# A change to a kernel

A Trainium2 kernel in Tile. Each change is traced through the code before it is run; then its result is given, and at the end why.

## The inputs

From the reference program:

~~~python
D_MODEL = 1024
BATCH = 1
SEQ = 1024
DEPTH = 1
HEAD_DIM = 64
NA_HEADS = 8
NA_WIDTH = NA_HEADS * HEAD_DIM
NA_KH = 8
NA_KW = 16
GRID_W = 64
SWA_Q_HEADS = 8
SWA_KV_HEADS = 2
SWA_WIDTH = SWA_Q_HEADS * HEAD_DIM
SWA_KV_WIDTH = SWA_KV_HEADS * HEAD_DIM
SWA_WINDOW = 128
SWA_BLOCK = 128
ROPE_THETA = 10000.0
MIX_WIDTH = NA_WIDTH + SWA_WIDTH
LN_EPS = 1e-5
MASK_VALUE = -1e30
SECTION_WIDTHS = (NA_WIDTH, NA_WIDTH, NA_WIDTH, NA_WIDTH, SWA_WIDTH, SWA_KV_WIDTH, SWA_KV_WIDTH, SWA_WIDTH)
IN_WIDTH = sum(SECTION_WIDTHS)
SPLIT_POINTS = tuple(sum(SECTION_WIDTHS[:i + 1]) for i in range(len(SECTION_WIDTHS) - 1))
DEEPNORM_ALPHA = (2.0 * DEPTH) ** 0.25
DEEPNORM_BETA = (8.0 * DEPTH) ** -0.25
kernel_name = "hymba_natten_swa_deepnorm_encoder"
_drawn_inputs = setup_inputs
def setup_inputs(seed: int = 0) -> dict:
    key = jax.random.key(seed)
    k_x, k_in, k_rpb, k_sink, k_out, k_g, k_b = jax.random.split(key, 7)
    x = jax.random.normal(k_x, (BATCH, SEQ, D_MODEL), jnp.float32)
    col_scale = jnp.concatenate([
        jnp.ones((2 * NA_WIDTH,), jnp.float32),
        jnp.full((NA_WIDTH,), DEEPNORM_BETA, jnp.float32),
        jnp.ones((NA_WIDTH + SWA_WIDTH + SWA_KV_WIDTH,), jnp.float32),
        jnp.full((SWA_KV_WIDTH,), DEEPNORM_BETA, jnp.float32),
        jnp.ones((SWA_WIDTH,), jnp.float32),
    ])
    w_in = jax.random.normal(k_in, (DEPTH, D_MODEL, IN_WIDTH), jnp.float32) * (D_MODEL ** -0.5) * col_scale
    rel_pos_bias = 0.02 * jax.random.normal(k_rpb, (DEPTH, NA_HEADS, 2 * NA_KH - 1, 2 * NA_KW - 1), jnp.float32)
    sink_logits = 0.5 * jax.random.normal(k_sink, (DEPTH, SWA_Q_HEADS), jnp.float32)
    w_out = jax.random.normal(k_out, (DEPTH, MIX_WIDTH, D_MODEL), jnp.float32) * (MIX_WIDTH ** -0.5) * DEEPNORM_BETA
    ln_gain = 1.0 + 0.02 * jax.random.normal(k_g, (DEPTH, D_MODEL), jnp.float32)
    ln_bias = 0.02 * jax.random.normal(k_b, (DEPTH, D_MODEL), jnp.float32)
    return {"x": x, "w_in": w_in, "rel_pos_bias": rel_pos_bias, "sink_logits": sink_logits,
            "w_out": w_out, "ln_gain": ln_gain, "ln_bias": ln_bias}
def setup_inputs(seed=0):
    import zlib
    import numpy as np
    out = dict(_drawn_inputs(seed))
    spreads = {}
    factors = {'rel_pos_bias': 64.0, 'sink_logits': 64.0, 'ln_gain': 7.316, 'ln_bias': 7.415}
    for name, (base, spread) in spreads.items():
        noise = np.random.default_rng([zlib.crc32(name.encode()), seed]).standard_normal(out[name].shape)
        drawn = base * np.exp(spread * noise) if base else spread * noise
        out[name] = __import__('jax').numpy.asarray(drawn.astype(out[name].dtype))
    for name, factor in factors.items():
        out[name] = (out[name] * factor).astype(out[name].dtype)
    return out
~~~

## The kernel

This version passes the check below.

~~~python
from contextlib import ExitStack
import concourse.bass as bass
import concourse.tile as tile
from concourse import mybir
from concourse.masks import make_identity
F32 = mybir.dt.float32
F32R = mybir.dt.float32r
F16 = mybir.dt.float16
I32 = mybir.dt.int32
AF = mybir.ActivationFunctionType
ALU = mybir.AluOpType
S = 1024
D = 1024
HD = 64
GW = 64
ROWS = 16
KT = D // 128
ALPHA = 2.0 ** 0.25
EPS = 1e-5
NEG = -1e30
PSCALE = 2.0 ** 14
LTT, LPP, BP, BH, BR, ND, NA, NX, F1 = 1, 5, 2, 7, 3, 1, 1, 4, 0.2
NSPLIT, NP = 4, 2
ORDER = ["zb0", "z0", "zb1", "kb", "qb0", "z1", "qb1", "zb2", "qb2", "k0", "qb3", "zb3", "q0", "k1", "q1",
         "k2", "q2", "z2", "k3", "q3", "z3"]
NPRO = 6
FILL = ORDER[NPRO:]
FILL_AT = [0, 8, 17, 25, 33, 41, 49, 57, 66, 74, 81, 89, 97, 105, 112, 120, 123, 126, 128, 131, 134]
ZTAG = {"z3": "zv", "zb3": "zc", "z2": "zs"}
X1AT = 4
VA_AT = [50, 53, 56, 59]
WO_TAG = ("wr", "wr", "wr", "wh", "wl", "wh", "wl", "wh", "wl")
M_AT = [105, 112, 115]
WO_LD = [111, 112, 113, 121, 122, 123, 129, 130, 131]
WIN0 = (0, 8, 24, 40)
WINW = (24, 32, 32, 24)
NKEY = tuple(12 * w for w in WINW)
BOFF = (0, NKEY[0], NKEY[0], NKEY[0] + NKEY[1])
BTOT = 2 * (NKEY[0] + NKEY[1] + NKEY[3])
ROPE_PERM = list(range(0, 16)) + list(range(32, 48)) + list(range(16, 32)) + list(range(48, 64))
SWAP = list(range(16, 32)) + list(range(0, 16))
def hybrid_block(ctx, tc, xT, x, wt, wv, wo, bias, sink, gain, lbias, cos, sin, bmask, out):
    nc = tc.nc
    PS = bass.MemoryType.PSUM
    const = ctx.enter_context(tc.tile_pool(name="const", bufs=1))
    big = ctx.enter_context(tc.tile_pool(name="big", bufs=32))
    wp = ctx.enter_context(tc.tile_pool(name="wp", bufs=3))
    zp = ctx.enter_context(tc.tile_pool(name="zp", bufs=1))
    dram = ctx.enter_context(tc.tile_pool(name="dram", bufs=1, space=bass.MemoryType.DRAM))
    ps2 = ctx.enter_context(tc.tile_pool(name="ps2", bufs=2, space=PS))
    ps1 = ctx.enter_context(tc.tile_pool(name="ps1", bufs=1, space=PS))
    def bank(tag):
        bufs = {"pj": 2, "s": 3, "t": 2, "ot": 1}[tag]
        return (ps1 if bufs == 1 else ps2).tile([128, 512], F32, tag=tag, name=f"ps_{tag}", bufs=bufs)
    vd = dram.tile([4, S, 256], F16, name="vd")
    vwin = [dram.tile([4, ROWS, WINW[b] * 256], F16, name=f"vwin{b}") for b in range(4)]
    def half_tile(name):
        return big.tile([128, 512], F32R, tag="big", name=name)
    xh, xl = {}, {}
    for half in range(2):
        for k in range(KT):
            xh[half, k] = half_tile(f"xh{half}{k}")
            xl[half, k] = half_tile(f"xl{half}{k}")
    zt = {}
    def zslot(name, tag="z"):
        return zp.tile([128, S], F32, tag=tag, name=name, bufs=5 if tag == "z" else 1)
    identf = const.tile([128, 128], F32, name="identf")
    make_identity(nc, identf)
    vb = zp.tile([128, 8, 2, 2, HD], F16, tag="zv", name="vb", bufs=1)
    vsc = const.tile([128, 6], F32, name="vsc")
    vsch = const.tile([128, 6], F32, name="vsch")
    bm = const.tile([128, 384], F32, name="bm")
    sk = const.tile([128, 8], F32, name="sk")
    nsk = const.tile([128, 8], F32, name="nsk")
    raws, parts, tiles = {}, {}, {}
    def stk(kind):
        if kind == "q":
            return tiles["kq"].tile([128, S], F32R, tag="qs", name="qs", bufs=4)
        return tiles["kq"].tile([128, S], F32R, tag="ks", name="ks", bufs=8)
    ENG = ("act", "dve", "pool", "sp")
    queues = {e: [] for e in ENG}
    clock = {"step": None}
    class Op:
        def __init__(self, eng, fn, deps, prio):
            self.eng, self.fn, self.deps, self.step = eng, fn, [d for d in deps if d is not None], None
            self.prio, self.born, self.lag = prio, clock["step"], 2 if eng == "sp" else 0
        def emit(self):
            self.fn()
            self.step = -1 if clock["step"] is None else clock["step"]
    def enq(eng, fn, *deps, prio=1):
        op = Op(eng, fn, deps, prio)
        if clock["step"] is None:
            op.emit()
        else:
            queues[eng].append(op)
        return op
    def pop(eng, n):
        q = queues[eng]
        ready = [op for op in q if all(d.step is not None and d.step + d.lag < clock["step"] for d in op.deps)]
        for op in sorted(ready, key=lambda op: op.prio)[:n]:
            q.remove(op)
            op.emit()
    def need(*ops):
        for op in ops:
            if op.step is None:
                need(*op.deps)
                queues[op.eng].remove(op)
                op.emit()
    NH = 2 * len(ORDER)
    def w_load(m):
        if m < NH:
            raw = wp.tile([128, 4, 128], F32, tag="wr", name=f"wr{m}", bufs=3)
            nc.sync.dma_start(raw, wt[m // 2, m % 2])
            raws[m] = raw
    def w_split(m):
        if m >= NH:
            return
        def hi():
            h = wp.tile([128, 4, 128], F32R, tag="wh", name=f"wh{m}")
            l = wp.tile([128, 4, 128], F32R, tag="wl", name=f"wl{m}")
            parts[m] = (h, l)
            nc.scalar.copy(h, raws[m])
        def lo():
            h, l = parts[m]
            nc.gpsimd.tensor_sub(l, raws.pop(m), h.bitcast(F32))
        o = enq("act", hi, load_ops.get(("w", m)))
        o = enq("pool", lo, o)
        w_ops[m] = o
        load_ops["w", m + 3] = enq("sp", lambda: w_load(m + 3), o)
    w_ops, stk_ops, load_ops = {}, {}, {}
    stks = {}
    def split_q(p, half, src, dep=None):
        sl = slice(512 * half, 512 * half + 512)
        grid = not isinstance(p, str)
        ops = []
        def aps(j):
            if ("q", p, j) not in stks:
                stks["q", p, j] = stk("q")
            t = stks["q", p, j]
            a, o = slice(64 * j, 64 * j + 64), slice(64 - 64 * j, 128 - 64 * j)
            if grid:
                hi, lo = (t[r, sl].rearrange("p (b r c) -> p r b c", b=4, r=8) for r in (a, o))
                return hi, lo, src[a].rearrange("p (r b c) -> p r b c", b=4, r=8)
            return t[a, sl], t[o, sl], src[a]
        def hi(j):
            h, l, v = aps(j)
            nc.scalar.copy(h, v)
        def lo(j):
            h, l, v = aps(j)
            nc.vector.tensor_sub(l, v, h.bitcast(F32))
        prio = 0 if dep is None else 1
        for j in range(2):
            o = enq("act", lambda j=j: hi(j), dep, prio=prio)
            ops.append(enq("dve", lambda j=j: lo(j), o, prio=prio))
        stk_ops.setdefault(p, []).extend(ops)
        return ops
    def split_k(p, half, src, dep=None):
        sl = slice(512 * half, 512 * half + 512)
        ops, dup = [], []
        def aps(j):
            if ("kh", p, j) not in stks:
                stks["kh", p, j] = stk("kh")
                stks["kl", p, j] = stk("kl")
            return (stks["kh", p, j], stks["kl", p, j],
                    slice(64 * j, 64 * j + 64), slice(64 - 64 * j, 128 - 64 * j))
        def hi(j):
            h, l, a, o = aps(j)
            nc.scalar.activation(h[a, sl], src[a], AF.Copy, scale=0.125)
        def lo(j):
            h, l, a, o = aps(j)
            nc.vector.scalar_tensor_tensor(l[a, sl], src[a], 0.125, h[a, sl].bitcast(F32),
                                           op0=ALU.mult, op1=ALU.subtract)
        def dup_(j, w):
            h, l, a, o = aps(j)
            t = (h, l)[w]
            nc.gpsimd.tensor_copy(t[o, sl], t[a, sl])
        prio = 0 if dep is None else 1
        for j in range(2):
            o1 = enq("act", lambda j=j: hi(j), dep, prio=prio)
            o2 = enq("dve", lambda j=j: lo(j), o1, prio=prio)
            ops.append(o2)
            dup.append(enq("pool", lambda j=j: dup_(j, 0), o1))
            dup.append(enq("pool", lambda j=j: dup_(j, 1), o2))
        stk_ops.setdefault(p, []).extend(dup)
        return ops
    def rope(ps, half):
        live = clock["step"] is not None
        sl = slice(512 * half, 512 * half + 512)
        eng, mul = ("pool", nc.gpsimd) if live else ("dve", nc.vector)
        raw = tiles["ap"].tile([128, 512], F32, tag="va", name="rp_raw", bufs=5)
        sw = tiles["ap"].tile([128, 512], F32, tag="va", name="rp_sw", bufs=5)
        o1 = enq("act", lambda: nc.scalar.copy(raw, ps), prio=0)
        o2 = enq("dve", lambda: nc.vector.stream_shuffle(sw, raw, SWAP), o1)
        o3 = enq(eng, lambda: mul.tensor_mul(raw, raw, tiles["cos"][:, sl]), o2)
        o4 = enq(eng, lambda: mul.tensor_mul(sw, sw, tiles["sin"][:, sl]), o2)
        o5 = enq(eng, lambda: mul.tensor_add(raw, raw, sw), o3, o4)
        return raw, o1, o5
    def evac(name, half, ps):
        sl = slice(512 * half, 512 * half + 512)
        kind = name.rstrip("0123")
        p = int(name[-1]) if name[-1].isdigit() else 0
        if kind in ("kb", "qb"):
            raw, o1, o5 = rope(ps, half)
            if kind == "kb":
                split_k("b", half, raw, o5)
            else:
                split_q(f"b{p}", half, raw, o5)
            return [o1]
        if kind == "k":
            return split_k(p, half, ps)
        if kind == "q":
            return split_q(p, half, ps)
        e = 4 + p if kind == "zb" else p
        if half == 0:
            zt[e] = zslot(f"z{e}", ZTAG.get(name, "z"))
        if name in ORDER[:3]:
            nc.scalar.activation(zt[e][:, sl], ps, AF.Silu)
            return []
        o = enq("act", lambda: nc.scalar.activation(zt[e][:, sl], ps, AF.Tanh, scale=0.5), prio=0)
        o2 = enq("dve", lambda: nc.vector.scalar_tensor_tensor(
            zt[e][:, sl], zt[e][:, sl], 1.0, ps, op0=ALU.add, op1=ALU.mult), o, prio=0)
        stk_ops.setdefault(name, []).append(o2)
        return [o2]
    def z_col(e):
        c = e if e < 4 else 4 + (e - 4) // 2
        return (vsc if e in (4, 0, 5) else vsch)[:, c:c + 1]
    groups = []
    def new_group():
        if len(groups) >= 2:
            need(*groups[-2])
        return bank("pj")
    def project(name):
        n = ORDER.index(name)
        w_split(2 * n + 2)
        for half in range(2):
            ps = new_group()
            for k in range(KT):
                if k % 4 == 0:
                    need(w_ops[2 * n + k // 4])
                h, l = parts[2 * n + k // 4]
                if half == 1 and k == 4:
                    w_split(2 * n + 3)
                for i, (a, b) in enumerate(((h, xh), (h, xl), (l, xh))):
                    nc.tensor.matmul(ps, a[:, k % 4, :], b[half, k],
                                     start=(k == 0 and i == 0), stop=(k == KT - 1 and i == 2))
                    if not (k == KT - 1 and i == 2):
                        yield
            groups.append(evac(name, half, ps))
            yield
    fill = []
    def pump_all(names):
        fill.extend(project(n) for n in names)
        pump(10 ** 6)
    def pump(n):
        while n > 0 and fill:
            try:
                next(fill[0])
                n -= 1
            except StopIteration:
                fill.pop(0)
    with ExitStack() as vctx:
        vp = vctx.enter_context(tc.tile_pool(name="vp", bufs=2))
        vw = vctx.enter_context(tc.tile_pool(name="vw", bufs=1))
        wvh, wvl = [], []
        warm = vp.tile([128, 512], F16, name="warm", bufs=1)
        nc.vector.memset(warm, 0.0)
        ps = bank("ot")
        for _ in range(6):
            nc.tensor.matmul(ps, warm[:, :128], warm, start=True, stop=True)
        def load_x(half, k, cuts=(0, 512)):
            raw = vp.tile([128, 512], F32, tag="xr", name="xraw", bufs=4)
            for a, b in zip(cuts, cuts[1:]):
                nc.sync.dma_start(raw[:, a:b], xT[half, k, :, a:b])
                yield
            for a, b in zip(cuts, cuts[1:]):
                (nc.scalar.copy if len(cuts) == 2 else nc.vector.tensor_copy)(xh[half, k][:, a:b], raw[:, a:b])
                yield
            for a, b in zip(cuts, cuts[1:]):
                nc.vector.tensor_sub(xl[half, k][:, a:b], raw[:, a:b], xh[half, k][:, a:b].bitcast(F32))
                yield
        def load_wv(k, cuts=(0, 640)):
            raw = vp.tile([128, 640], F32, tag="wvr", name="wvraw", bufs=3)
            for a, b in zip(cuts, cuts[1:]):
                nc.sync.dma_start(raw[:, a:b], wv[k, :, a:b])
                yield
            h = vw.tile([128, 640], F32R, name=f"wvh{k}")
            l = vw.tile([128, 640], F32R, name=f"wvl{k}")
            wvh.append(h)
            wvl.append(l)
            for a, b in zip(cuts, cuts[1:]):
                nc.scalar.copy(h[:, a:b], raw[:, a:b])
                yield
            for a, b in zip(cuts, cuts[1:]):
                nc.vector.tensor_sub(l[:, a:b], raw[:, a:b], h[:, a:b].bitcast(F32))
                yield
        def interleave(*gens):
            gens = list(gens)
            while gens:
                gens = [g for g in gens if next(g, g) is not g]
        def v_mms(ps, t, a, k, passes=(0, 1, 2)):
            ts = slice(128 * (t % 4), 128 * (t % 4) + 128)
            cs = slice(320 * a, 320 * a + 320)
            for i in passes:
                lh, rh = ((xh, wvh), (xl, wvh), (xh, wvl))[i]
                nc.tensor.matmul(ps[:, :320], lh[t // 4, k][:, ts], rh[k][:, cs],
                                 start=(k == 0 and i == 0), stop=(k == KT - 1 and i == 2))
        v32 = [vw.tile([128, 640], F32, name=f"v32_{t}") for t in range(8)]
        vmax = vw.tile([128, 640], F32, name="vmax")
        nc.vector.memset(vmax, 0.0)
        def v_out(ps, t, a):
            cs = slice(320 * a, 320 * a + 320)
            nc.scalar.copy(v32[t][:, cs], ps[:, :320])
            nc.vector.scalar_tensor_tensor(vmax[:, cs], v32[t][:, cs], -1.0, vmax[:, cs], op0=ALU.mult, op1=ALU.max)
            nc.vector.tensor_max(vmax[:, cs], vmax[:, cs], v32[t][:, cs])
        tags = ("pj", "pj", "s", "s", "t", "t", "s", "ot")
        banks = [bank(t) for t in tags]
        with tc.manual_schedule():
            first = load_wv(0, (0, 320, 640)), load_x(0, 0, (0, 256, 512))
            for i in (0, 1, 1):
                next(first[i])
            interleave(*first)
            interleave(load_wv(1), load_x(0, 1))
            for k in range(KT):
                if k + 2 < KT:
                    interleave(load_wv(k + 2), load_x(0, k + 2))
                if k >= X1AT:
                    interleave(load_x(1, 2 * (k - X1AT)))
                    interleave(load_x(1, 2 * (k - X1AT) + 1))
                for ps in ([0], [1], [2]) if k == 0 else ([0, 1, 2],):
                    for a in range(2):
                        for t in range(4):
                            v_mms(banks[2 * t + a], t, a, k, ps)
            for m in range(3):
                w_load(m)
            w_split(0)
            w_split(1)
            for nm, src, tag in (("cos", cos, "zc"), ("sin", sin, "zs")):
                tiles[nm] = zslot(nm, tag)
                nc.sync.dma_start(tiles[nm], src)
            nc.sync.dma_start(bm, bmask)
            nc.sync.dma_start(sk, sink)
            nc.vector.tensor_scalar_mul(nsk, sk, -1.0)
            for i in range(8):
                v_out(banks[i], i // 2, i % 2)
            for i in range(8):
                ps = bank(tags[i])
                for k in range(KT):
                    v_mms(ps, 4 + i // 2, i % 2, k)
                v_out(ps, 4 + i // 2, i % 2)
        pump_all(["zb0"])
        cm = vw.tile([128, 5], F32, name="cm")
        p2 = vw.tile([128, 5], F32, name="p2")
        ss = vw.tile([128, 2, 5], F32, name="ss")
        for i0, i1 in ((0, 4), (4, 5)):
            ps = bank("s")
            for i in range(i0, i1):
                nc.tensor.transpose(ps[:, 128 * (i - i0):128 * (i - i0) + 128], vmax[:, 128 * i:128 * i + 128], identf)
            nc.vector.tensor_reduce(cm[:, i0:i1], ps[:, :128 * (i1 - i0)].rearrange("p (i c) -> p i c", c=128),
                                    axis=mybir.AxisListType.X, op=ALU.max)
        nc.vector.tensor_scalar_max(cm, cm, 2.0 ** -100)
        nc.vector.tensor_scalar(p2.bitcast(I32), cm.bitcast(I32), 0x7F800000, None, op0=ALU.bitwise_and)
        nc.vector.tensor_scalar_mul(ss[:, 1, :], p2, 2.0 ** -14)
        nc.vector.reciprocal(ss[:, 0, :], ss[:, 1, :])
        nc.vector.tensor_scalar_mul(ss[:, 1, :], ss[:, 1, :], 1.0 / PSCALE)
        scr = vw.tile([128, 640], F32, name="scr")
        for i0, i1 in ((0, 4), (4, 5)):
            ps = bank("s")
            for i in range(i0, i1):
                nc.tensor.transpose(ps[:, 128 * (i - i0):128 * (i - i0) + 128],
                                    ss[:, 0, i:i + 1].to_broadcast([128, 128]), identf)
            nc.vector.tensor_copy(scr[:, 128 * i0:128 * i1], ps[:, :128 * (i1 - i0)])
        nc.vector.tensor_copy(vsc[:, 0:4], ss[:, 1, 0:4])
        for j in range(2):
            for d in range(2):
                nc.vector.tensor_copy(vsc[64 * d:64 * d + 64, 4 + j:5 + j], ss[64 * j:64 * j + 64, 1, 4:5])
        nc.vector.tensor_scalar_mul(vsch, vsc, 0.5)
        for t in range(8):
            vt = vp.tile([128, 10, 2, HD], F16, tag="vt", name=f"vt{t}", bufs=3)
            v3 = v32[t].rearrange("p (h e) -> p h e", e=HD)
            nc.vector.tensor_mul(v32[t], v32[t], scr)
            nc.scalar.copy(vt[:, :, 0, :], v3)
            nc.vector.tensor_sub(vt[:, :, 1, :], v3, vt[:, :, 0, :])
            nc.gpsimd.tensor_scalar_mul(vb[:, t], vt[:, 8:10], 1.0)
            nc.sync.dma_start(
                vd[:, 128 * t:128 * t + 128, :].rearrange("q p e -> p q e"),
                vt[:, 0:8].rearrange("p (q h) i e -> p q (h i e)", h=2))
        for b in range(4):
            nc.sync.dma_start(vwin[b], vd.rearrange("q (r c) e -> q r (c e)", c=GW)[
                :, :, 256 * WIN0[b]:256 * (WIN0[b] + WINW[b])])
    tiles["kq"] = ctx.enter_context(tc.tile_pool(name="kq", bufs=4, reuse_waits="tile"))
    actx = ExitStack()
    ap = actx.enter_context(tc.tile_pool(name="ap", bufs=3, reuse_waits="tile"))
    tiles["ap"] = ap
    va = {}
    def gather_v(p, b):
        w = WINW[b]
        t = ap.tile([128, 4, 256], F16, tag="va", name=f"va{p}_{b}", bufs=5)
        bulk["last"] = bulk["step"]
        nc.sync.dma_start(t[:4 * w], vwin[b][p].rearrange("(g i) (c e) -> (i c) g e", g=4, e=256))
        va[p, b] = t
    def unit_list():
        us = []
        for p in range(4):
            for j in range(2):
                for i in range(8):
                    us.append(("b", p, j, i, i % 2 == 1))
        for p in range(4):
            for j in range(2):
                for b in range(4):
                    for half in range(2):
                        us.append(("a", p, j, (b, half), half == 1))
        return us
    units = unit_list()
    split = [ap.tile([128, 3, 2, 128], F16, name=f"split{i}", bufs=1) for i in range(NSPLIT)]
    sns = [ap.tile([128, 388], F32, name=f"sn{i}", bufs=1) for i in range(2)]
    for t in split:
        nc.gpsimd.memset(t, 0.0)
    LD = 4
    bulk = {"last": None, "step": None}
    st = {}
    on = {}
    def geom(u):
        g, p, j, t, _ = u
        if g == "a":
            b, half = t
            w = WINW[b]
            return NKEY[b], [4 * w] * 3
        lo, hi = max(t - 1, 0), min(t + 2, 8)
        return 128 * (hi - lo), [128] * (hi - lo)
    def stage_load(u):
        g, p, j, t, _ = u
        n, _c = geom(u)
        if g == "a":
            b, half = t
            if half == 0 and b != 2:
                bulk["last"] = clock["step"] + 1
                bt = ap.tile([128, 2, 384], F32, tag="bs", name="bias", bufs=BR)
                o = 2 * BOFF[b]
                nc.sync.dma_start(bt[:, :, :n], bias[2 * p + j, :, o:o + 2 * n].rearrange("p (h n) -> p h n", h=2))
                st["bias"] = bt
            st[u, "b"] = st["bias"][:, half, :n]
    def stage_qk(u):
        g, p, j, t, _ = u
        n, _c = geom(u)
        ps = bank("s")
        if g == "a":
            b, half = t
            q = stks["q", p, j][:, 512 * half + 128 * b:512 * half + 128 * b + 128]
            sl = [stks[w, p, j].rearrange("p (r c) -> p r c", c=GW)[
                :, 4 * half:4 * half + 12, WIN0[b]:WIN0[b] + WINW[b]] for w in ("kh", "kl")]
            bias_t = st.pop((u, "b"))
            init = 3e38
        else:
            q = stks["q", f"b{p}", j][:, 128 * t:128 * t + 128]
            lo = max(t - 1, 0) * 128
            kv = p // 2
            sl = [stks[w, "b", kv][:, lo:lo + n] for w in ("kh", "kl")]
            bias_t = bm[:, 128 if t == 0 else 0:(128 if t == 0 else 0) + n]
            h = 2 * p + j
            init = nsk[:, h:h + 1]
        nc.tensor.matmul(ps[:, :n], q, sl[0], start=True, stop=False)
        nc.tensor.matmul(ps[:, :n], q, sl[1], start=False, stop=True)
        s0 = sns[units.index(u) % 2]
        sn = s0[:, 384 - n:]
        if g == "b" and t < 2:
            nc.vector.tensor_copy(s0[:, 384:385], nsk[:, h:h + 1])
        nm = ap.tile([128, 1], F32, tag="nm", name="nm", bufs=6)
        nc.vector.tensor_tensor_reduce(sn[:, :n], ps[:, :n], bias_t, -1.0, init,
                                       op0=ALU.add, op1=ALU.min, accum_out=nm)
        st[u, "sn"] = sn
        st[u, "ps"] = ps
        st[u, "nm"] = nm
    def stage_exp(u):
        n, _c = geom(u)
        m = n + 1 if u[0] == "b" else n
        sn, nm = st.pop((u, "sn")), st.pop((u, "nm"))
        pt = st.pop((u, "ps"))
        k = units.index(u) % 4
        if k == 0:
            st["sm"] = ap.tile([128, 4], F32, tag="sm", name="sm", bufs=4)
        sm = st["sm"]
        st[units.index(u) // 4, "sm"] = sm
        nc.scalar.activation(pt[:, :m], sn[:, :m], AF.Exp, bias=nm, scale=-1.0, accum_out=sm[:, k:k + 1])
        st[u, "p"] = pt
    def stage_tr(u):
        g, p, j, t, _ = u
        n, ch = geom(u)
        pt = st.pop((u, "p"))
        c, m = ch[0], len(ch)
        hl = split[units.index(u) % NSPLIT]
        src = pt[:, :n].rearrange("p (k c) -> p k c", c=c)
        nc.scalar.activation(hl[:, :m, 0, :c], src, AF.Copy, scale=PSCALE)
        nc.vector.scalar_tensor_tensor(hl[:, :m, 1, :c], src, PSCALE, hl[:, :m, 0, :c],
                                       op0=ALU.mult, op1=ALU.subtract)
        tr = ap.tile([128, 6, 128], F16, tag="tr", name="tr", bufs=BH)
        nc.sync.dma_start(tr[:, :2 * m, :], hl[:, :m].rearrange("p k i c -> p (k i c)"), transpose=True)
        st[u, "tr"] = tr
    def quad(q):
        g, p, j, t, _ = units[4 * q]
        return g, p, j, t // 4 if g == "b" else t[0] // 2
    def stage_pv(q):
        ps = st[q, "o"] = bank("t")
        for m in range(4):
            u = units[4 * q + m]
            g, p, j, t, _ = u
            n, ch = geom(u)
            tr = st.pop((u, "tr"))
            c = ch[0]
            mms = []
            for i in range(len(ch)):
                if g == "a":
                    b, half = t
                    v = [va[p, b][:c, i + half, 128 * j + 64 * e:128 * j + 64 * e + 64] for e in range(2)]
                else:
                    v = [vb[:, max(t - 1, 0) + i, p // 2, e, :] for e in range(2)]
                ph, pl = tr[:c, 2 * i, :], tr[:c, 2 * i + 1, :]
                mms += [(ph, v[0]), (ph, v[1]), (pl, v[0])]
            for i, (a, b_) in enumerate(mms):
                nc.tensor.matmul(ps[:, HD * m:HD * m + HD], a, b_, start=(i == 0), stop=(i == len(mms) - 1))
    def stage_on(q):
        g, p, j, h = quad(q)
        ps = st.pop((q, "o"))
        ri = ap.tile([128, 4], F32, tag="ri", name="ri", bufs=4)
        nc.vector.reciprocal(ri, st.pop((q, "sm")))
        if j == 0:
            on[g, p, h] = ap.tile([128, 4, 2, HD], F32, tag="on", name="on", bufs=2)
        nc.vector.tensor_mul(on[g, p, h][:, :, j, :], ps[:, :4 * HD].rearrange("p (m e) -> p m e", e=HD),
                             ri.unsqueeze(2).to_broadcast([128, 4, HD]))
    def stage_ot(q):
        g, p, j, h = quad(q)
        if j == 0:
            return
        need(*stk_ops.get(f"zb{p}" if g == "b" else f"z{p}", ()))
        ps = bank("ot")
        o = on.pop((g, p, h))
        for i in range(4):
            nc.tensor.transpose(ps[:, 128 * i:128 * i + 128], o[:, i].rearrange("p h e -> p (h e)"), identf)
        if g == "b":
            z = zt[4 + p][:, 512 * h:512 * h + 512]
            nc.vector.scalar_tensor_tensor(z, ps, z_col(4 + p), z, op0=ALU.mult, op1=ALU.mult)
        else:
            for i in range(2):
                b = 2 * h + i
                z = zt[p].rearrange("p (r c) -> p r c", c=GW)[:, :, 16 * b:16 * b + 16]
                src = ps[:, 256 * i:256 * i + 256].rearrange("p (r c) -> p r c", c=16)
                nc.vector.scalar_tensor_tensor(z, src, z_col(p), z, op0=ALU.mult, op1=ALU.mult)
    pump_all(ORDER[1:NPRO])
    fill.extend(project(n) for n in FILL)
    FILL_N = [48] * len(FILL) + [9] * 5
    pumped = [0]
    def pump_to(u):
        n = 0
        for k, c in enumerate(FILL_N):
            u0, u1 = FILL_AT[k], FILL_AT[k + 1]
            n += int(c * min(max((u - u0) / (u1 - u0), 0), 1))
        pump(n - pumped[0])
        pumped[0] = max(n, pumped[0])
    mh, ml = {}, {}
    EO = (4, 5, 6, 7, 0, 1, 2, 3)
    def m_alloc(e, pair):
        mh[e], ml[e] = (stk(pair) for _ in range(2))
    def m_split(e, sl, hi, lo):
        hi(mh[e][:, sl], zt[e][:, sl])
        lo(ml[e][:, sl], zt[e][:, sl], mh[e][:, sl].bitcast(F32))
    WO_SEQ = [(e, a) for a in range(2) for e in EO[:3]] + [(e, a) for e in EO[3:] for a in range(2)]
    wo_parts = {}
    wo_raw = {}
    def wo_load(n):
        if n < 16:
            raw = wp.tile([128, 512], F32, tag=WO_TAG[n % 9], name=f"wor{n}", bufs=3)
            e, a = WO_SEQ[n]
            nc.sync.dma_start(raw, wo[e, :, 512 * a:512 * a + 512])
            wo_raw[n] = raw
    wo_ops = {}
    def wo_split(n):
        def hi():
            wo_parts[n] = [half_tile(f"wo{w}{n}") for w in "hl"]
            copy = nc.vector.tensor_copy if clock["step"] is None else nc.scalar.copy
            copy(wo_parts[n][0], wo_raw[n])
        def lo():
            h, l = wo_parts[n]
            eng.tensor_sub(l, wo_raw.pop(n), h.bitcast(F32))
        eng, q = (nc.vector, "dve") if n % 3 == 2 else (nc.gpsimd, "pool")
        o = enq("act" if clock["step"] is not None else "dve", hi, load_ops.get(("wo", n)))
        o = enq(q, lo, o)
        wo_ops[n] = o
        if n >= 6:
            wo_load(n + 9)
    m_ops = {}
    def m_queue(e):
        m_alloc(e, "q" if e == 6 else "k")
        m_ops[e] = []
        for h in (slice(0, 512), slice(512, S)):
            o = enq("act", lambda h=h: nc.scalar.copy(mh[e][:, h], zt[e][:, h]))
            m_ops[e].append(enq("pool", lambda h=h: nc.gpsimd.tensor_sub(
                ml[e][:, h], zt[e][:, h], mh[e][:, h].bitcast(F32)), o))
    LT, LP = LTT, LPP
    LO = LP + 4
    NU = len(units)
    def out_mms(t, a, ps, es, c=None):
        w = 512 if c is None else 256
        o = 0 if c is None else 256 * c
        ts, cs = slice(128 * t, 128 * t + 128), slice(o, o + w)
        ps = ps[:, o:o + w]
        for e in es:
            n = WO_SEQ.index((e, a))
            if n in wo_ops:
                need(wo_ops[n], *m_ops.get(e, ()))
            woh, wol = wo_parts[n]
            for i, (lh, rh) in enumerate(((mh[e], woh), (mh[e], wol), (ml[e], woh))):
                nc.tensor.matmul(ps, lh[:, ts], rh[:, cs],
                                 start=(e == EO[0] and i == 0), stop=(e == EO[-1] and i == 2))
                yield
    obank = {}
    def out_head(t, halves, tag):
        for a in halves:
            if tag == "pj":
                obank[t, a] = new_group()
                groups.append([])
            else:
                obank[t, a] = bank(tag)
        for e in EO[:3]:
            for a in halves:
                yield from out_mms(t, a, obank[t, a], [e])
    def final():
        actx.close()
        fp = ctx.enter_context(tc.tile_pool(name="fp", bufs=2, reuse_waits="tile"))
        eps = fp.tile([128, 1], F32, name="eps", bufs=1)
        nc.vector.memset(eps, EPS)
        m_alloc(7, "k")
        m_alloc(0, "k")
        m_alloc(1, "q")
        for e in (2, 3):
            mh[e] = fp.tile([128, S], F32R, name=f"mh{e}", bufs=1)
            ml[e] = fp.tile([128, S], F32R, name=f"ml{e}", bufs=1)
        for n in range(9, 15):
            wo_load(n)
        for e in EO[3:]:
            m_split(e, slice(0, 512), nc.scalar.copy, nc.vector.tensor_sub)
            for n in (WO_SEQ.index((e, 0)), WO_SEQ.index((e, 1))):
                wo_split(n)
        for e in EO[3:]:
            m_split(e, slice(512, S), nc.scalar.copy, nc.vector.tensor_sub)
        gb, bb = zslot("gb"), zslot("bb")
        nc.sync.dma_start(gb, gain.partition_broadcast(128))
        nc.sync.dma_start(bb, lbias.partition_broadcast(128))
        xrs, stats = {}, {}
        def x_load(t):
            if t < 8:
                xrs[t] = fp.tile([128, D], F32, tag="xr", name="xr", bufs=NX)
                nc.sync.dma_start(xrs[t], x[t])
        def residual(t, a, ps, c=None):
            if a == 0:
                stats[t] = fp.tile([128, 4, 6], F32, tag="stats", name="stats")
            for k in range(2) if t == 7 and c is None else (c,):
                w = 512 if k is None else 256
                o = 0 if k is None else 256 * k
                xv = xrs[t][:, 512 * a + o:512 * a + o + w]
                nc.vector.scalar_tensor_tensor(xv, xv, ALPHA, ps[:, o:o + w], op0=ALU.mult, op1=ALU.add)
                nc.vector.bn_stats(stats[t][:, a if k is None else 2 * a + k, :], xv)
        def row_stats(t):
            mv = fp.tile([128, 2], F32, tag="mv", name="mv")
            nc.vector.bn_aggr(mv, stats[t][:, :4 if t == 7 else 2, :])
            sd = fp.tile([128, 1], F32, tag="sd", name="sd")
            nc.scalar.activation(sd, mv[:, 1:2], AF.Sqrt, bias=eps)
            return mv, sd
        def row_scale(mv, sd):
            rstd = fp.tile([128, 1], F32, tag="rstd", name="rstd")
            nc.vector.reciprocal(rstd, sd)
            nmr = fp.tile([128, 1], F32, tag="nmr", name="nmr")
            nc.vector.scalar_tensor_tensor(nmr, mv[:, 0:1], -1.0, rstd, op0=ALU.mult, op1=ALU.mult)
            return rstd, nmr
        def norm_last(t):
            ts = slice(128 * t, 128 * t + 128)
            xr = xrs[t]
            mv, sd = row_stats(t)
            h0, h1, h2 = slice(0, 448), slice(448, 736), slice(736, 1024)
            nc.vector.scalar_tensor_tensor(xr[:, h0], xr[:, h0], mv[:, 0:1], gb[:, h0], op0=ALU.subtract, op1=ALU.mult)
            rstd, nmr = row_scale(mv, sd)
            for h in (h2, h1):
                nc.scalar.activation(xr[:, h], xr[:, h], AF.Identity, bias=nmr, scale=rstd)
            nc.vector.scalar_tensor_tensor(xr[:, h0], xr[:, h0], rstd, bb[:, h0], op0=ALU.mult, op1=ALU.add)
            nc.sync.dma_start(out[ts, h0], xr[:, h0])
            for h, eng in ((h2, nc.gpsimd), (h1, nc.vector)):
                eng.tensor_mul(xr[:, h], xr[:, h], gb[:, h])
                eng.tensor_add(xr[:, h], xr[:, h], bb[:, h])
            nc.sync.dma_start(out[ts, h1], xr[:, h1])
            nc.scalar.dma_start(out[ts, h2], xr[:, h2])
        def norm(t):
            ts = slice(128 * t, 128 * t + 128)
            xr = xrs[t]
            mv, sd = row_stats(t)
            h0, h1 = slice(0, 512), slice(512, 1024)
            nc.vector.scalar_tensor_tensor(xr[:, h0], xr[:, h0], mv[:, 0:1], gb[:, h0], op0=ALU.subtract, op1=ALU.mult)
            rstd, nmr = row_scale(mv, sd)
            nc.scalar.activation(xr[:, h1], xr[:, h1], AF.Identity, bias=nmr, scale=rstd)
            nc.vector.scalar_tensor_tensor(xr[:, h0], xr[:, h0], rstd, bb[:, h0], op0=ALU.mult, op1=ALU.add)
            nc.sync.dma_start(out[ts, h0], xr[:, h0])
            nc.gpsimd.tensor_mul(xr[:, h1], xr[:, h1], gb[:, h1])
            nc.gpsimd.tensor_add(xr[:, h1], xr[:, h1], bb[:, h1])
            nc.sync.dma_start(out[ts, h1], xr[:, h1])
        for t in range(NX):
            x_load(t)
        for t, a, tag in ((1, 1, "t"), (2, 1, "t"), (3, 1, "ot")):
            obank[t, a] = bank(tag)
            list(out_mms(t, a, obank[t, a], EO[:3]))
        for e in EO[3:]:
            for t in range(4):
                for a in range(2):
                    list(out_mms(t, a, obank[t, a], [e]))
                    if e == EO[-1]:
                        residual(t, a, obank[t, a])
                        if a == 0 and t > 0:
                            norm(t - 1)
                            x_load(t - 1 + NX)
        tags = iter(("pj", "pj", "s", "s", "t", "t", "s", "ot"))
        for t in range(4, 7):
            for a in range(2):
                ps = bank(next(tags))
                list(out_mms(t, a, ps, EO))
                residual(t, a, ps)
                if a == 0:
                    norm(t - 1)
                    x_load(t - 1 + NX)
        ps = bank(next(tags))
        list(out_mms(7, 0, ps, EO))
        residual(7, 0, ps)
        norm(6)
        for c in range(2):
            ps = bank(next(tags) if c == 0 else "pj")
            list(out_mms(7, 1, ps, EO, c))
            residual(7, 1, ps, c)
        norm_last(7)
    fill.extend(out_head(t, (a,), tag) for t, a, tag in ((0, 0, "pj"), (1, 0, "pj"), (3, 0, "s"), (2, 0, "s"), (0, 1, "s")))
    clock["step"] = 0
    with tc.manual_schedule():
        for i in range(-LD, NU + LO):
            if 0 <= i + LD < NU:
                stage_load(units[i + LD])
            if i < 0:
                continue
            clock["step"] = i
            per, h = divmod(i, 16)
            bulk["step"] = i
            if i in VA_AT:
                gather_v(0, VA_AT.index(i))
            if i in WO_LD:
                n = WO_LD.index(i)
                load_ops["wo", n] = enq("sp", lambda n=n: wo_load(n))
            if i - 3 in WO_LD[:6]:
                wo_split(WO_LD.index(i - 3))
            if i in M_AT:
                m_queue(4 + M_AT.index(i))
            if bulk["last"] != i or (queues["sp"] and i - queues["sp"][0].born > 2):
                pop("sp", 1)
            if i < NU:
                u = units[i]
                if u[3] in (0, (0, 0)) and u[2] == 0:
                    need(*stk_ops[f"b{u[1]}" if u[0] == "b" else u[1]])
                stage_qk(u)
            q, m = divmod(i - LP - 3, 4)
            if m == 0 and 0 <= q - 1 < NU // 4:
                stage_ot(q - 1)
            if m == 0 and 0 <= q < NU // 4:
                stage_pv(q)
            if 0 <= i - LT < NU:
                stage_tr(units[i - LT])
            pump_to(i + F1)
            if m in (0, 2) and 0 <= q < NU // 4:
                g, p, j, h = quad(q)
                if g == "a" and j == 1 and p < 3:
                    gather_v(p + 1, 2 * h + m // 2)
            if m == 1 and 0 <= q < NU // 4:
                stage_on(q)
            pop("dve", ND if i < M_AT[1] else 2)
            if i < NU:
                stage_exp(units[i])
            pop("act", NA if i < M_AT[0] else 2)
            pop("pool", NP)
            pump_to(i + 1)
        pump(10 ** 6)
        need(*[op for q in queues.values() for op in q])
        clock["step"] = None
        final()
def _host(inputs):
    import numpy as np
    x = np.asarray(inputs["x"])[0]
    w = np.asarray(inputs["w_in"])[0]
    rpb = np.asarray(inputs["rel_pos_bias"])[0]
    arr = {}
    arr["xT"] = np.ascontiguousarray(x.T.reshape(8, 128, 2, 512).transpose(2, 0, 1, 3))
    arr["x"] = np.ascontiguousarray(x.reshape(8, 128, 1024))
    offs = np.cumsum([0, 512, 512, 512, 512, 512, 128, 128, 512])
    perm = np.array(ROPE_PERM)
    perm2 = np.concatenate([perm, 64 + perm])
    cols = {}
    for p in range(4):
        r = np.arange(128 * p, 128 * p + 128)
        cols[f"q{p}"], cols[f"k{p}"], cols[f"z{p}"] = offs[0] + r, offs[1] + r, offs[3] + r
        cols[f"qb{p}"], cols[f"zb{p}"] = offs[4] + 128 * p + perm2, offs[7] + r
    cols["kb"] = offs[5] + perm2
    idx = np.concatenate([cols[n] for n in ORDER])
    arr["wt"] = np.ascontiguousarray(w[:, idx].reshape(2, 4, 128, 21, 128).transpose(3, 0, 2, 1, 4))
    vidx = np.concatenate([offs[2] + np.arange(512), offs[6] + np.arange(128)])
    arr["wv"] = np.ascontiguousarray(w[:, vidx].reshape(8, 128, 640))
    arr["wo"] = np.ascontiguousarray(np.asarray(inputs["w_out"])[0].reshape(8, 128, 1024))
    bt = np.full((8, 128, BTOT), NEG, np.float32)
    rr, cc = np.divmod(np.arange(128), 16)
    for half in range(2):
        for b in (0, 1, 3):
            r, c = rr + 8 * half, cc + 16 * b
            kr = np.repeat(np.arange(12) + 4 * half, WINW[b])
            kc = np.tile(np.arange(WINW[b]) + WIN0[b], 12)
            r0, c0 = np.clip(r - 4, 0, 8), np.clip(c - 8, 0, 48)
            ok = ((kr[None] >= r0[:, None]) & (kr[None] < r0[:, None] + 8)
                  & (kc[None] >= c0[:, None]) & (kc[None] < c0[:, None] + 16))
            pi, ki = np.nonzero(ok)
            o = 2 * BOFF[b] + half * NKEY[b]
            bt[:, pi, o + ki] = rpb[:, kr[ki] - r[pi] + 7, kc[ki] - c[pi] + 15]
    arr["bias"] = bt
    arr["sink"] = np.ascontiguousarray(np.broadcast_to(np.asarray(inputs["sink_logits"]), (128, 8)))
    arr["gain"] = np.ascontiguousarray(np.asarray(inputs["ln_gain"])[0])
    arr["lbias"] = np.ascontiguousarray(np.asarray(inputs["ln_bias"])[0])
    inv = (10000.0 ** (-np.arange(0, 64, 2).astype(np.float64) / 64)).astype(np.float32)
    ang = np.arange(1024, dtype=np.float32)[None, :] * inv[:, None]
    c, s = np.cos(ang.astype(np.float64)), np.sin(ang.astype(np.float64))
    f = np.concatenate([np.arange(16), np.arange(16), np.arange(16, 32), np.arange(16, 32)])
    sg = np.tile(np.repeat([-1.0, 1.0], 16), 2)
    arr["cos"] = np.tile(c[f], (2, 1)).astype(np.float32)
    arr["sin"] = np.tile(s[f] * sg[:, None], (2, 1)).astype(np.float32)
    d = np.arange(384)[None, :] - 128 - np.arange(128)[:, None]
    arr["bmask"] = np.where(np.abs(d) <= 128, 0.0, NEG).astype(np.float32)
    return arr
_NAMES = ["xT", "x", "wt", "wv", "wo", "bias", "sink", "gain", "lbias", "cos", "sin", "bmask"]
def kernel(**inputs):
    import concourse.bacc as bacc
    from concourse.bass_utils import run_bass_kernel_spmd
    host = _host(inputs)
    nc = bacc.Bacc("TRN2", target_bir_lowering=False, num_devices=1)
    arrays, args = {}, []
    for name in _NAMES:
        a = host[name]
        arrays[f"in_{name}"] = a
        args.append(nc.dram_tensor(f"in_{name}", a.shape, mybir.dt.from_np(a.dtype), kind="ExternalInput").ap())
    o = nc.dram_tensor("out_0", (1024, 1024), F32, kind="ExternalOutput").ap()
    with tile.TileContext(nc, schedule_with_timeline_sim=True) as tc, ExitStack() as ctx:
        hybrid_block(ctx, tc, *args, o)
    r = run_bass_kernel_spmd(nc, [arrays], core_ids=[0])
    return r.results[0]["out_0"].reshape(1, 1024, 1024)
~~~

## The check

Each version is built for the chip and then run in the instruction-level simulator with its race detector on. The run must end, and the outputs must be finite and agree with the reference within bounds. A version can fail by a data race, a semaphore race, a deadlock, NaN or inf, wrong values, a read of memory that it has not written, or a refusal by the build. The simulator fills memory that was never written with NaN and refuses most reads of bytes that still belong to an earlier tile. Tile gives a tile its slot at its first write; tiles of one tag take their slots in the order in which the code first writes them, while other ready work may be reordered; a deadlock over slots is found when the kernel is built.

## Change 1, to the kernel above

~~~diff
--- before.py
+++ after.py
@@ -25,13 +25,13 @@
          "k2", "q2", "z2", "k3", "q3", "z3"]
 NPRO = 6
 FILL = ORDER[NPRO:]
-FILL_AT = [0, 8, 17, 25, 33, 41, 49, 57, 66, 74, 81, 89, 97, 105, 112, 120, 123, 126, 128, 131, 134]
+FILL_AT = [0, 8, 17, 25, 33, 41, 49, 57, 66, 74, 81, 89, 97, 105, 112, 121, 128, 132, 135]
 ZTAG = {"z3": "zv", "zb3": "zc", "z2": "zs"}
 X1AT = 4
 VA_AT = [50, 53, 56, 59]
 WO_TAG = ("wr", "wr", "wr", "wh", "wl", "wh", "wl", "wh", "wl")
-M_AT = [105, 112, 115]
-WO_LD = [111, 112, 113, 121, 122, 123, 129, 130, 131]
+M_AT = [105, 112, 115, 121]
+WO_LD = [106, 109, 112, 122, 129, 130, 131, 132, 133]
 WIN0 = (0, 8, 24, 40)
 WINW = (24, 32, 32, 24)
 NKEY = tuple(12 * w for w in WINW)
@@ -546,7 +546,7 @@
                 nc.vector.scalar_tensor_tensor(z, src, z_col(p), z, op0=ALU.mult, op1=ALU.mult)
     pump_all(ORDER[1:NPRO])
     fill.extend(project(n) for n in FILL)
-    FILL_N = [48] * len(FILL) + [9] * 5
+    FILL_N = [48] * len(FILL) + [18, 18, 12]
     pumped = [0]
     def pump_to(u):
         n = 0
@@ -562,7 +562,7 @@
     def m_split(e, sl, hi, lo):
         hi(mh[e][:, sl], zt[e][:, sl])
         lo(ml[e][:, sl], zt[e][:, sl], mh[e][:, sl].bitcast(F32))
-    WO_SEQ = [(e, a) for a in range(2) for e in EO[:3]] + [(e, a) for e in EO[3:] for a in range(2)]
+    WO_SEQ = [(e, a) for a in range(2) for e in EO[:4]] + [(e, a) for e in EO[4:] for a in range(2)]
     wo_parts = {}
     wo_raw = {}
     def wo_load(n):
@@ -584,7 +584,7 @@
         o = enq("act" if clock["step"] is not None else "dve", hi, load_ops.get(("wo", n)))
         o = enq(q, lo, o)
         wo_ops[n] = o
-        if n >= 6:
+        if n >= 4:
             wo_load(n + 9)
     m_ops = {}
     def m_queue(e):
@@ -612,34 +612,35 @@
                                  start=(e == EO[0] and i == 0), stop=(e == EO[-1] and i == 2))
                 yield
     obank = {}
-    def out_head(t, halves, tag):
-        for a in halves:
+    def out_head(ts, es, tag):
+        for t in ts:
             if tag == "pj":
-                obank[t, a] = new_group()
+                obank[t, 0] = new_group()
                 groups.append([])
-            else:
-                obank[t, a] = bank(tag)
-        for e in EO[:3]:
-            for a in halves:
-                yield from out_mms(t, a, obank[t, a], [e])
+            elif tag is not None:
+                obank[t, 0] = bank(tag)
+        for e in es:
+            for t in ts:
+                yield from out_mms(t, 0, obank[t, 0], [e])
     def final():
         actx.close()
         fp = ctx.enter_context(tc.tile_pool(name="fp", bufs=2, reuse_waits="tile"))
         eps = fp.tile([128, 1], F32, name="eps", bufs=1)
         nc.vector.memset(eps, EPS)
-        m_alloc(7, "k")
         m_alloc(0, "k")
         m_alloc(1, "q")
         for e in (2, 3):
             mh[e] = fp.tile([128, S], F32R, name=f"mh{e}", bufs=1)
             ml[e] = fp.tile([128, S], F32R, name=f"ml{e}", bufs=1)
-        for n in range(9, 15):
+        for n in range(9, 13):
             wo_load(n)
-        for e in EO[3:]:
+        for n in range(4, 8):
+            wo_split(n)
+        for e in EO[4:]:
             m_split(e, slice(0, 512), nc.scalar.copy, nc.vector.tensor_sub)
             for n in (WO_SEQ.index((e, 0)), WO_SEQ.index((e, 1))):
                 wo_split(n)
-        for e in EO[3:]:
+        for e in EO[4:]:
             m_split(e, slice(512, S), nc.scalar.copy, nc.vector.tensor_sub)
         gb, bb = zslot("gb"), zslot("bb")
         nc.sync.dma_start(gb, gain.partition_broadcast(128))
@@ -701,10 +702,10 @@
             nc.sync.dma_start(out[ts, h1], xr[:, h1])
         for t in range(NX):
             x_load(t)
-        for t, a, tag in ((1, 1, "t"), (2, 1, "t"), (3, 1, "ot")):
-            obank[t, a] = bank(tag)
-            list(out_mms(t, a, obank[t, a], EO[:3]))
-        for e in EO[3:]:
+        for t, tag in ((0, "s"), (1, "t"), (2, "t"), (3, "ot")):
+            obank[t, 1] = bank(tag)
+            list(out_mms(t, 1, obank[t, 1], EO[:4]))
+        for e in EO[4:]:
             for t in range(4):
                 for a in range(2):
                     list(out_mms(t, a, obank[t, a], [e]))
@@ -731,7 +732,7 @@
             list(out_mms(7, 1, ps, EO, c))
             residual(7, 1, ps, c)
         norm_last(7)
-    fill.extend(out_head(t, (a,), tag) for t, a, tag in ((0, 0, "pj"), (1, 0, "pj"), (3, 0, "s"), (2, 0, "s"), (0, 1, "s")))
+    fill.extend((out_head((0, 1), EO[:3], "pj"), out_head((2, 3), EO[:3], "s"), out_head(range(4), EO[3:4], None)))
     clock["step"] = 0
     with tc.manual_schedule():
         for i in range(-LD, NU + LO):
@@ -747,7 +748,7 @@
             if i in WO_LD:
                 n = WO_LD.index(i)
                 load_ops["wo", n] = enq("sp", lambda n=n: wo_load(n))
-            if i - 3 in WO_LD[:6]:
+            if i - 3 in WO_LD[:4]:
                 wo_split(WO_LD.index(i - 3))
             if i in M_AT:
                 m_queue(4 + M_AT.index(i))
~~~

### Trace

1. Hunks in order.
 - `FILL_AT`, `M_AT`, `WO_LD`: steps at which projections, the fourth mix split and the output-weight loads (tags `wr`, `wh`, `wl`) are emitted.
 - `FILL_N`: three filler chunks 18, 18, 12.
 - `WO_SEQ`: n=0..3 are (4..7, 0), n=4..7 are (4..7, 1), n=8..15 the rest.
 - `wo_split`: chained load from n>=4.
 - `out_head`: takes tile lists; PSUM tags `pj`, `s`, or none.
 - `final`: `m_alloc(7)` removed, loads 9..12, splits 4..7 added, heads for a=1 in banks `s`, `t`, `t`, `ot`.
 - Loop: only n<4 is split inside it, at steps 109, 112, 115, 125; these take `big` tiles.

2. Counts. `FILL_AT` has 19 entries, and `FILL_N` has 15+3=18. A projection makes 24 yields per half, 48 in all. The first head is 3 e's × 2 t's × 3 matmuls = 18, the second 18, the third 1×4×3 = 12. They agree with the constants.

3. Loads. The loop loads n=0..8, `final` loads 9..12, and splits 4..7 call `wo_load` for 13, 14, 15 and 16, where 16 is stopped by `if n < 16`. Each piece is loaded once before its split. `mh[7]` is now written by `m_queue(7)` at step 121 (`M_AT.index(121)` = 3), which replaces the removed `m_alloc(7, "k")`. Names are covered.

4. Banks. The a=0 heads hold both `pj` and two `s`. The a=1 heads hold the third `s`, both `t` and `ot`. That makes eight groups in eight banks, each with its own bank, so no `start` clears another group's bits.

5. Question: when is the first `big` tile of `wo_split(0)` written, and which slot can it get? `big` has `bufs=32`, and `xh`, `xl` over 2 halves and 8 k's are exactly 32 tiles. Every projection reads all eight pairs of each half. The last is z3, so none is free before z3 reads it. z3 is `FILL[14]`, running from `FILL_AT[14]` = 112 to 121. Previously the first split was enqueued at 114, after z3 had begun; now it is enqueued at 109.

6. Exact step of the `wor0` load. It is enqueued at 106. `stage_load(units[110])` is index 46 of the grid list, 46%8=6, that is b=3, half 0, so it sets `bulk["last"]` to 106. The dummy load `w42` went at 105: split 39 was enqueued at 103, its copy at 103, its subtraction at 104. The queue head at 106 is `w43`, born at 105, so 106-105 > 2 is false and nothing pops. At 107 `w43` is not ready: k3's two prio-0 copies take 105, the two copies of `m_queue(4)` take 106, the copy of split 40 goes at 107 and its subtraction at 108. So `wor0` is emitted at 107.

7. Exact step of the copy `hi` of `wo_split(0)`. Its dependency is an "sp" op with lag 2, so 107+2 < clock first holds at 110. No earlier op fills both Act places at 110: q3 half 0's copies were enqueued at the end of 108 (24th yield; `int(48*4/7)` = 27) and went at 109. So `hi` is emitted at step 110 in `pop("act", ...)`, after `stage_exp(units[110])` and before `stage_tr(units[110])`, which comes at step 111.

8. Question: is that only a stall of ScalarE? It waits for a `big` slot. The earliest possible is `xh[0, 0]`, whose last reader is the third matmul of z3 half 0, k=0. z3's first matmul is emitted at step 112: `pump_to(112.2)` gives `int(48*0.2/9)` = 1. If TensorE can reach those matmuls without later ScalarE work, the stall resolves.

9. TensorE's path there. `qk(111)` takes the `s` bank of unit 108, and `qk(112)` that of unit 109, whose `stage_tr` was emitted at step 110 before `hi`. Unit 112 reads q3 columns 0:128, j=0, written by the copies at 109 and the subtraction at 110. `need(*stk_ops[3])` places half 1's copies behind `hi`, but they write columns 512 on. `stage_pv(26)` uses units 104..107, done by then. None of these blocks.

10. z3's own bank: `pj` has two buffers, so z3 half 0 takes the one of q3 half 0. Its readers are the two Act copies at 109 and two VectorE subtractions, `nc.vector.tensor_sub(l, v, h.bitcast(F32))`. `ND` is 1 while i < `M_AT[1]` = 112, and each needs its copy from an earlier step: j=0 goes at 110, j=1 at 111. At step 111 `pop("dve", ...)` comes after `stage_tr(units[110])`. Hence VectorE's order at 111 is: the `scalar_tensor_tensor` of unit 110, then the j=1 subtraction.

11. That `scalar_tensor_tensor` reads `hl[:, :m, 0, :c]`, written by the ScalarE copy of the same `stage_tr`, which sits behind `hi` on ScalarE. The Trainium skill's PSUM page states that the ScalarE and VectorE queues are strict FIFO, and `tc.manual_schedule()` surrounds the loop. The circle:
 - ScalarE `hi` waits for the slot of an `xh`/`xl` tile, so for z3's matmuls;
 - z3's first matmul waits for the `pj` bank, so for the j=1 subtraction;
 - that subtraction stands behind unit 110's `scalar_tensor_tensor`;
 - which waits for unit 110's ScalarE copy, behind `hi`.

12. Could another slot break it? The other 31 `big` tiles are released no earlier, since all are read by z3. The second `pj` bank belongs to q3 half 1, whose copies are emitted at 112, also behind `hi`. No line opens the circle.

13. The `wr` side: `wor2` goes to the sync queue at 112, before the subtraction of split 41 (enqueued at the end of 110, copy at 111, subtraction at 112 after the sp pop). By itself this only delays the sync queue, because the subtraction needs no later load.

14. Weighing. Indices, counts, bank ownership and chained loads close. Moving `WO_LD[0]` from 111 to 106 puts the first `big` write ahead of the last readers of the `x` tiles and closes a four-link wait circle fixed by emission order, not by timing. The forecast is a deadlock over slots, found at build.

Verdict before the run: it deadlocks (chance of passing: 7 in 100).

### Result

The version deadlocked.

~~~text
DeadlockException: Deadlock detected!
Tile woh0_4644 (needed by I-4646, InstTensorCopy from kernel.py::579) is waiting for a slot of tag 'big' of pool 'big' (bufs=32); all of that tag's slots are held by xh00_80, xh01_82, xh02_84, xh03_86, xh04_88, xh05_90, xh06_92, xh07_94, xh10_96, xh11_98, xh12_100, xh13_102, xh14_104, xh15_106, xh16_108, xh17_110, xl00_81, xl01_83, xl02_85, xl03_87, xl04_89, xl05_91, xl06_93, xl07_95, xl10_97, xl11_99, xl12_101, xl13_103, xl14_105, xl15_107, xl16_109, xl17_111.
Tile ps_pj_4729 (needed by I-4730, InstMatmult from kernel.py::244) is waiting for a slot of tag 'pj' of pool 'ps2' (bufs=2); all of that tag's slots are held by ps_pj_4479, ps_pj_4598.
If the tiles on a line above must be live at the same time, raise bufs= for their tag or give some of them another tag.
  line 847, in kernel: with tile.TileContext(nc, schedule_with_timeline_sim=True) as tc, ExitStack() as ctx:
~~~

## Trying a fix

Steps 7 to 12 found it. `woh0_4644` is the `hi` of `wo_split(0)`, facing 32 held `xh`/`xl` slots; `ps_pj_4729` is z3's bank, with `ps_pj_4479` and `ps_pj_4598` held. `WO_LD` set it off; the first copy must follow z3's opening matmuls.

~~~diff
--- before.py
+++ after.py
@@ -32,5 +32,5 @@
 WO_TAG = ("wr", "wr", "wr", "wh", "wl", "wh", "wl", "wh", "wl")
 M_AT = [105, 112, 115, 121]
-WO_LD = [106, 109, 112, 122, 129, 130, 131, 132, 133]
+WO_LD = [111, 112, 113, 122, 129, 130, 131, 132, 133]
 WIN0 = (0, 8, 24, 40)
 WINW = (24, 32, 32, 24)
~~~

The first load goes at 111, so `hi` goes at 114. By then `pump_to(114.2)` has emitted 11 z3 matmuls, freeing three pairs of `big` tiles, and both q3 subtractions of the `pj` bank went by 111. By 115 five pairs are read. `m_queue(7)` finds `ks` slots after `qk(119)`. The remaining risk is a second fault in the new heads or in `final`, hidden by the first; the counts and banks recounted there close. Chance of passing: 90 in 100.

The patched version passed the check.

The run confirms that loads from 111, and so splits from 114, let the build and the check finish; the patched version was not run on a chip. The patch cures the fault. It gives up the earlier start of three output-weight loads and keeps the fourth mix split, the new `WO_SEQ` and the regrouped heads. Moving the third load from 112 to 113 was not tested alone.

## Why change 1 failed

The deciding rule comes from the message and the check: a first write waits until a slot of its tag is free. The emission order that `tc.manual_schedule()` keeps on ScalarE and VectorE closes the circle. Before the change, `wo_split(0)` was enqueued at 114, after z3's first matmuls had been emitted, so the tiles it needed could be released.

On a chip. The build stops while the instructions are being ordered, so no program exists and nothing reaches a chip.

The trace in hindsight. Steps 5, 7, 10 and 11 decided it, and the message confirms both slot waits.

Step 6 is false in "its subtraction at 108". Two Pool operations per step go to k3's duplicates and to `m_queue(4)`, which stand ahead in the queue, so it goes at 109. `wor0` still leaves at 107.

Step 8 is false in "The earliest possible is `xh[0, 0]`", and step 12 in "The other 31 `big` tiles are released no earlier". `xl[0, 0]` has its last reader in z3's second matmul, one before `xh[0, 0]`. Both follow z3's first matmul, so the circle stands.

The delay in step 13 was not named a failure; in the patched version `wor2` is enqueued at 113, after that subtraction.

To carry over. When a load or split is moved earlier under a manual schedule, find the step at which its first write to a full tag is emitted, and check that the held tiles' last readers can run without anything queued behind that write on the same in-order engine.
